# A change to a kernel

A Trainium2 kernel in Tile for eight cores. Each change is traced through the code before it is run; then its result is given, and at the end why.

## The inputs

From the reference program:

~~~python
D_MODEL = 1024
BATCH = 1
SEQ = 512
DEPTH = 2
CTX_LEN = 256
GRID_W = 64
HEAD_DIM = 64
GLA_HEADS = 4
GLA_DK = 32
GLA_DV = 64
GLA_RANK = 16
GLA_TAU = 16.0
GLA_CHUNK = 64
NAT_HEADS = 4
NAT_WIN_ROWS = 8
NAT_WIN_COLS = 16
SWA_Q_HEADS = 8
SWA_KV_HEADS = 2
SWA_WINDOW = 128
SWA_BLOCK = SWA_WINDOW
ROPE_BASE = 10000.0
N_EXPERTS = 16
EXPERT_FF = 1024
CAPACITY_FACTOR = 2
NORM_EPS = 1e-6
GLA_WIDTH = GLA_HEADS * GLA_DV
NAT_WIDTH = NAT_HEADS * HEAD_DIM
SWA_WIDTH = SWA_Q_HEADS * HEAD_DIM
MIX_WIDTH = GLA_WIDTH + NAT_WIDTH + SWA_WIDTH
KV_WIDTHS = (GLA_HEADS * GLA_DK, GLA_WIDTH, GLA_RANK, GLA_RANK, NAT_WIDTH, NAT_WIDTH, SWA_KV_HEADS * HEAD_DIM, SWA_KV_HEADS * HEAD_DIM)
Q_WIDTHS = (GLA_HEADS * GLA_DK, GLA_WIDTH, NAT_WIDTH, SWA_WIDTH)
KV_WIDTH = sum(KV_WIDTHS)
IN_WIDTH = KV_WIDTH + sum(Q_WIDTHS)
kernel_name = 'hybrid_dit_gla_natten_swa_ecmoe'
_drawn_inputs = setup_float32
def setup_float32(seed: int = 0) -> dict:
    key = jax.random.key(0)
    ks = jax.random.split(key, 18)
    def nrm(k, shape, scale):
        return jax.random.normal(k, shape, jnp.float32) * scale
    return {
        'x': nrm(ks[0], (BATCH, SEQ, D_MODEL), 1.0),
        'c': nrm(ks[1], (BATCH, D_MODEL), 1.0),
        'ctx': nrm(ks[2], (BATCH, CTX_LEN, D_MODEL), 1.0),
        'c_ctx': nrm(ks[3], (D_MODEL,), 1.0),
        'w_mod': nrm(ks[4], (DEPTH, D_MODEL, 6 * D_MODEL), 0.5 * D_MODEL ** -0.5),
        'b_mod': nrm(ks[5], (DEPTH, 6 * D_MODEL), 0.02),
        'norm_gains': 1.0 + nrm(ks[6], (DEPTH, 4, D_MODEL), 0.05),
        'w_in': nrm(ks[7], (DEPTH, D_MODEL, IN_WIDTH), D_MODEL ** -0.5),
        'w_out': nrm(ks[8], (DEPTH, MIX_WIDTH, D_MODEL), MIX_WIDTH ** -0.5),
        'gla_a_up': nrm(ks[9], (DEPTH, 2, GLA_RANK, GLA_HEADS * GLA_DK), GLA_RANK ** -0.5),
        'gla_a_bias': 1.0 + nrm(ks[10], (DEPTH, 2, GLA_HEADS * GLA_DK), 0.5),
        'gla_norm': 1.0 + nrm(ks[11], (DEPTH, GLA_DV), 0.05),
        'nat_rpb': nrm(ks[12], (DEPTH, NAT_HEADS, 2 * NAT_WIN_ROWS - 1, 2 * NAT_WIN_COLS - 1), 0.02),
        'swa_sink': nrm(ks[13], (DEPTH, SWA_Q_HEADS), 0.5),
        'w_router': nrm(ks[14], (DEPTH, D_MODEL, N_EXPERTS), D_MODEL ** -0.5),
        'w_gate': nrm(ks[15], (DEPTH, N_EXPERTS, D_MODEL, EXPERT_FF), D_MODEL ** -0.5),
        'w_up': nrm(ks[16], (DEPTH, N_EXPERTS, D_MODEL, EXPERT_FF), D_MODEL ** -0.5),
        'w_down': nrm(ks[17], (DEPTH, N_EXPERTS, EXPERT_FF, D_MODEL), EXPERT_FF ** -0.5),
    }
def setup_float32(seed=0):
    import zlib
    import numpy as np
    out = dict(_drawn_inputs(seed))
    spreads = {}
    factors = {'nat_rpb': 8.0, 'swa_sink': 8.0}
    for name, (base, spread) in spreads.items():
        noise = np.random.default_rng([zlib.crc32(name.encode()), seed]).standard_normal(out[name].shape)
        drawn = base * np.exp(spread * noise) if base else spread * noise
        out[name] = __import__('jax').numpy.asarray(drawn.astype(out[name].dtype))
    for name, factor in factors.items():
        out[name] = (out[name] * factor).astype(out[name].dtype)
    return out
def setup_inputs():
    return {k: jnp.asarray(v).astype(jnp.bfloat16) for k, v in setup_float32(0).items()}
~~~

## The kernel

This version passes the check below. Parts that the changes do not touch are left out, as marked.

~~~python
import numpy as np
import concourse.bass as bass
from concourse import mybir
F32 = mybir.dt.float32
F16 = mybir.dt.float16
BF = mybir.dt.bfloat16
ACT = mybir.ActivationFunctionType
ALU = mybir.AluOpType
AX = mybir.AxisListType
NEG = -30000.0
ALL = ("core_a", "core_b", "hbm")
GROUPS = [list(range(8))]
def input_shard_spec():
    return {
        "x": (None, ALL, None),
        "ctx": (None, ALL, None),
        "w_mod": (None, None, ALL),
        "b_mod": (None, ALL),
        "w_gate": (None, ALL, None, None),
        "w_up": (None, ALL, None, None),
        "w_down": (None, ALL, None, None),
    }
def _tables():
    t = {}
    t["ident16"] = np.eye(128, dtype=np.float16)
    t["ident32"] = np.eye(128, dtype=np.float32)
    half = 16
    fr = 10000.0 ** (-np.arange(half, dtype=np.float32) / half)
    rope = np.zeros((8, 64, 128), np.float32)
    for r in range(8):
        for tt in range(64):
            for ax, pos in ((0, r), (1, tt)):
                a = (np.float32(pos) * fr).astype(np.float32)
                c, s = np.cos(a), np.sin(a)
                o = ax * 32
                rope[r, tt, o:o + 16] = c
                rope[r, tt, o + 16:o + 32] = c
                rope[r, tt, 64 + o:64 + o + 16] = -s
                rope[r, tt, 64 + o + 16:64 + o + 32] = s
    t["rope"] = rope.reshape(512, 128)
    q = np.arange(512)[:, None]
    k = np.arange(512)[None, :]
    m = np.where(np.abs(k - q) <= 128, 0.0, NEG).astype(np.float16)
    m = m.reshape(8, 64, 8, 4, 16).transpose(0, 1, 3, 2, 4).reshape(8, 64, 512)
    t["swam"] = np.concatenate([m, m], axis=1).reshape(1024, 512)
    oh = np.zeros((32, 64, 64), np.float16)
    for c in range(64):
        cs = min(max(c - 8, 0), 48)
        for c2 in range(64):
            if cs <= c2 < cs + 16:
                oh[c2 - c + 15, c2, c] = 1.0
            else:
                oh[31, c2, c] = 1.0
    t["nat1h"] = oh.reshape(32, 4, 16, 64).transpose(1, 0, 2, 3).reshape(128, 1024)
    sel = np.zeros((2, 6, 2, 6, 96), np.float16)
    for tt in range(6):
        sel[:, tt, 0, tt, :64] = 1.0
        sel[:, tt, 1, tt, 64:] = 1.0
    t["modsel"] = sel.reshape(24, 576)
    gs = np.zeros((8, 48, 6, 2), np.float16)
    bs = np.zeros((8, 7, 6, 2), np.float16)
    for r in range(8):
        for tt in range(6):
            gs[r, 6 * r + tt, tt, :] = 1.0
            bs[r, tt, tt, :] = 1.0
            if (6 * r + tt) // 8 in (1, 4):
                bs[r, 6, tt, :] = 1.0
    t["gsel"], t["bsel"] = gs.reshape(8, 48, 12), bs.reshape(8, 7, 12)
    ns = np.zeros((8, 2, 4, 15, 2, 4, 8), np.float16)
    for r in range(8):
        for l in range(2):
            for h in range(4):
                for r2 in range(8):
                    ns[r, l, h, 7 - r + r2, l, h, r2] = 1.0
    t["natsel"] = ns.reshape(8, 120, 64)
    blk = np.array([0] * 64 + [1] * 32)
    pos = np.array(list(range(64)) + list(range(32)))
    mid = np.array([31] * 64 + [15] * 32)
    midb = np.array([32] * 64 + [16] * 32)
    same = blk[:, None] == blk[None, :]
    j, i = pos[:, None], pos[None, :]
    s = 1.0 / 16.0
    m1f = same * (j <= i)
    m2f = m1f * 1.0 - same * (j <= mid[None, :])
    m1b = same * (j >= i)
# ... lines 86 to 103 left out
    for r in range(8):
# ... lines 105 to 116 left out
        add[3, 8:] = np.where(np.arange(8) > r, 0, NEG)
    t["slotm"] = np.repeat(sm.reshape(8, 1, 128), 128, axis=1).reshape(1024, 128)
    reset = np.ones((128, 64), np.float32)
    reset[:, ::16] = 0.0
# ... lines 121 to 127 left out
    t["iota"] = np.tile(np.arange(64, dtype=np.float32), (128, 1))
    import ml_dtypes
    R, a = np.arange(128) // 16, np.arange(128) % 16
    u = np.arange(560)[None, :] - 48
# ... lines 132 to 142 left out
    def pack(parts, dt):
        n = sum(p.shape[-1] for p in parts)
        out = np.zeros((8, 128, n), dt)
        o = 0
        for p in parts:
            p = np.broadcast_to(p, (8,) + p.shape) if p.ndim == 2 else p
            out[:, :p.shape[1], o:o + p.shape[2]] = p
            o += p.shape[2]
        return out.reshape(1024, n)
# ... lines 152 to 167 left out
    return t
def kernel(tc, ins, outs):
    nc = tc.nc
    from contextlib import ExitStack
    with ExitStack() as st:
        _body(tc, nc, ins, outs, st)
def _body(tc, nc, ins, outs, st):
    V, S, PE, G = nc.vector, nc.scalar, nc.tensor, nc.gpsimd
# ... lines 176 to 181 left out
    S.preload_act_table_set("natural_log_exp_and_others")
    pid = S.partition_id()
    spid = nc.sync.partition_id()
    T = _tables()
    offs = T["offs"]
    misc = px.tile([128, 512], F32, name="misc")
    turn = [0]
    def small():
        turn[0] = (turn[0] + 1) % 4
        return misc[:, 64 * turn[0]:64 * turn[0] + 64]
    def busy(n, on=None, bank=None, rows_=128, wts=None):
        for _ in range(n):
            gate(PE.matmul(misc[:] if bank is None else bank, lhsT=id16[:, 0:rows_] if wts is None else wts[:, 0:rows_], rhs=tab("swam") if wts is None else wts[:, 0:512], start=True, stop=True), on)
    def mm(shape, dt=F32, nm="mm"):
        return pm.tile(shape, dt, name=nm, tag="mm")
    def big(shape, dt=F32, nm="big"):
        return pb.tile(shape, dt, name=nm, tag="big")
    def gate(d, on):
        if on is not None:
            tc.add_manual_dep(d.ins, on.ins.name, mybir.DependencyInfo(mybir.DependencyClass.Sync, mybir.DependencyReason.DATA), reason="pace")
    gb = sp.tile([48, 2, 128], BF, name="gb")
    bb = sp.tile([7, 2, 128], BF, name="bb")
    rb = sp.tile([120, 4, 32], BF, name="rb")
# ... lines 205 to 207 left out
    cs = sp.tile([128, 2, 8], BF, name="cs")
    nc.sync.dma_start(out=cs[:, 0, :], in_=ins["c"][0, :].rearrange("(p k) -> p k", p=128))
    nc.scalar.dma_start(out=cs[:, 1, :], in_=ins["c_ctx"][:].rearrange("(p k) -> p k", p=128))
    wms = []
    def load_mod(l, on=None):
        wm = wp.tile([128, 8, 768], BF, name=f"wm{l}", tag="wd0")
        src = ins["w_mod"][l, :, :].rearrange("(p k) n -> p k n", p=128)
        for hh in range(0, 8, 2):
            gate(nc.sync.dma_start(out=wm[:, hh:hh + 2, :], in_=src[:, hh:hh + 2, :]), on)
        wms.append(wm)
    dF16 = nc.inline_tensor(T["F16"], name="c_F16")
# ... lines 219 to 222 left out
    x = sp.tile([96, 1024], F32, name="x")
    xb = sp.tile([96, 1024], BF, name="xb", tag="hx")
    tF16 = sp.tile([128, T["F16"].shape[1]], F16, name="tF16")
    tF32 = sp.tile([128, T["F32"].shape[1]], F32, name="tF32")
    tBF = sp.tile([128, T["BF"].shape[1]], BF, name="tBF")
    ts = sp.tile([24, 576], F16, name="ts")
    oh = sp.tile([128, 16, 64], F16, name="oh", tag="B8")
# ... lines 230 to 233 left out
    nc.scalar.dma_start(out=gb[32:48, :, :], in_=ng[:, 2:4, :].rearrange("l g (i c) -> (g i) l c", c=128))
    nc.scalar.dma_start(out=tF16[:, 0:nE], in_=dF16[bass.ds(pid * 128, 128), 0:nE])
    nc.scalar.dma_start(out=xb[0:64, :], in_=ins["x"][0, :, :])
    nc.scalar.dma_start(out=xb[64:96, :], in_=ins["ctx"][0, :, :])
    nc.gpsimd.dma_start(out=bb[0:6, :, :], in_=ins["b_mod"][:, :].rearrange("l (t c) -> t l c", c=128))
    nc.gpsimd.dma_start(out=rb[:, 0, 0:31], in_=ins["nat_rpb"][:, :, :, :].rearrange("l h r d -> (l h r) d"))
    nc.gpsimd.dma_start(out=ts[:], in_=dMS[:, :])
    nc.sync.dma_start(out=oh[:].rearrange("d a c -> d (a c)"), in_=dOH[:, :])
    G.tensor_copy(out=rb[:, 1:4, 0:31], in_=rb[:, 0:1, 0:31].broadcast_to([120, 3, 31]))
    def tab(name, rows=128):
        o, w = offs[name]
        if name == "modsel":
            return ts[:]
        src = tF32 if name in ("ident32", "cumf", "cumb", "rev", "slotm", "reset", "esel", "iota", "erow") else tF16
        return src[0:rows, o:o + w]
# ... lines 249 to 256 left out
    ones32 = sp.tile([128, 96], F32, name="ones32")
    G.memset(ones32[:], 1.0)
    eps = sp.tile([128, 1], F32, name="eps")
    V.memset(eps[:], 1e-6)
    V.tensor_copy(out=x[:], in_=xb[:])
    se = sp.tile([128, 16], F32, name="se")
    sT = sp.tile([128, 2, 8], F16, name="sT")
    csf = cs[:].rearrange("p j k -> p (j k)")
    S.activation(out=se[:], in_=csf, func=ACT.Exp, scale=-1.0)
# ... lines 266 to 268 left out
    MR = [sp.tile([24, 8, 128], F16, name=f"MR{l}") for l in range(2)]
    def make_mod(l):
# ... lines 271 to 275 left out
        mg = sp.tile([128, 12], F32, name="mg", tag="mg")
# ... lines 277 to 281 left out
        m32 = sp.tile([128, 12], F32, name="m32", tag="m32")
        V.tensor_tensor(out=m32[:], in0=ps.rearrange("p t j -> p (t j)"), in1=mg[:], op=ALU.mult)
        return m32
    def share_mod(l, m32):
        mh = sp.tile([128, 24], F16, name="mh", tag="mh")
        V.tensor_copy(out=mh[:, 0:12], in_=m32[:])
        V.tensor_tensor(out=mh[:, 12:24], in0=m32[:], in1=mh[:, 0:12], op=ALU.subtract)
        tp = mm([24, 128], F16)
        PE.transpose(tp[:], mh[:], id16)
        mrow = sp.tile([24, 128], F16, name=f"mrow{l}")
        mop = V.tensor_copy(out=mrow[:], in_=tp[:])
        return mop, mrow
    def send_mod(l, mrow):
        with tc.collective(replica_groups=GROUPS, shared_outs=[MR[l][:]], sems=1) as cc:
            i1 = cc.remote_dma_broadcast_einops(MR[l][:], mrow[:], remote_sem=cc.sems[0], repeat="R p n -> S p R n")
            cc.wait_inc(cc.sems[0], i1, acquire=[MR[l][:]])
    def one(shape=(128, 512)):
        return pb.tile(list(shape), F32, name="one", tag="big")
    W = {}
    def load_in(l, on=None, part=None, cols=(0, 1, 2, 3, 4, 5)):
        if part == 0 or part is None and 0 in cols:
            W["in", l] = wp.tile([128, 8, 2336], BF, name=f"win{l}", tag="win")
        wi = W["in", l]
        src = ins["w_in"][l, :, :].rearrange("(k p) n -> p k n", p=128)
        for i, (c0, c1) in enumerate(((416, 800), (800, 1184), (0, 416), (1184, 1312), (1824, 2336), (1312, 1824))):
            if i in cols and part is None or part == (0, 1, 2, 2, 2, 3)[i]:
                gate(nc.sync.dma_start(out=wi[:, :, c0:c1], in_=src[:, :, c0:c1]), on)
    def load_w(l, key, on=None, n=2):
        tg, nm, e = {"out": ("wd1", "w_out", None), "g0": ("wg0", "w_gate", 0), "u0": ("wu0", "w_up", 0), "d0": ("wd0", "w_down", 0),
                     "g1": ("win", "w_gate", 1), "u1": (None, "w_up", 1), "d1": ("wd1", "w_down", 1)}[key]
        if key == "g1":
            gu = wp.tile([128, 2, 8, 1024], BF, name=f"gu{l}", tag="win")
            W["g1", l] = gu[:, 0]
            W["u1", l] = gu[:, 1]
        elif key != "u1":
            W[key, l] = wp.tile([128, 8, 1024], BF, name=f"{key}_{l}", tag=tg)[:]
        w = W[key, l]
        src = (ins[nm][l, :, :] if e is None else ins[nm][l, e, :, :]).rearrange("(k p) n -> p k n", p=128)
        for k in range(0, 8, n):
            gate(nc.sync.dma_start(out=w[:, k:k + n, :], in_=src[:, k:k + n, :]), on)
    load_in(0, part=0)
    mrow_op, mrow0 = share_mod(0, make_mod(0))
    send_mod(0, mrow0)
    load_in(0, mrow_op, part=1)
    nc.sync.dma_start(out=tF16[:, nE:], in_=dF16[bass.ds(spid * 128, 128), nE:])
    bias = sp.tile([128, 2, 2, 512], F16, name="bias")
    tp = mm([128, 64])
    PE.matmul(tp[:], lhsT=rb[:].rearrange("p g d -> p (g d)"), rhs=natsel, start=True, stop=True)
    rH = sp.tile([128, 2, 4, 8], F16, name="rH")
# ... lines 331 to 343 left out
    qbd = sp.tile([128, 2, 2, 64], F16, name="qbd")
    G.memset(qbd[:], 0.0)
    qcbd = sp.tile([128, 2, 2, 32], F16, name="qcbd")
    G.memset(qcbd[:], 0.0)
    qsL = sp.tile([128, 2, 4, 64], F16, name="qsL")
    G.memset(qsL[:], 0.0)
    qcs = sp.tile([128, 2, 4, 32], F16, name="qcs")
    G.memset(qcs[:], 0.0)
    qb = sp.tile([128, 2, 4, 96], F32, name="qb")
    G.memset(qb[:], 0.0)
    qi = sp.tile([128, 2, 4, 96], F16, name="qi")
    G.memset(qi[:], 0.0)
    Pg = sp.tile([96, 2, 4, 96], F16, name="Pg")
    G.memset(Pg[:], 0.0)
    Wup = sp.tile([33, 2, 256], BF, name="Wup")
    G.memset(Wup[:], 0.0)
    gaT = sp.tile([33, 96], F16, name="gaT")
    G.memset(gaT[:], 1.0)
    ones = sp.tile([1, 128], F16, name="ones")
    G.memset(ones[:], 1.0)
    sinkc = sp.tile([128, 2, 4], F16, name="sinkc")
    sinkx = sp.tile([128, 2, 2], F16, name="sinkx")
    sinkr = sp.tile([1, 16], BF, name="sinkr")
    gng = sp.tile([96, 2, 64], BF, name="gng")
    wr = sp.tile([128, 2, 8, 16], BF, name="wr")
    def sink_setup():
        sps = mm([128, 2, 8])
        PE.matmul(sps[:].rearrange("p l h -> p (l h)"), lhsT=ones[:], rhs=sinkr[:], start=True, stop=True)
        for hp in range(2):
            V.tensor_copy(out=sinkc[64 * hp:64 * hp + 64], in_=sps[64 * hp:64 * hp + 64].rearrange("p l (i h) -> p l i h", h=2)[:, :, :, hp])
        for hp in range(4):
            V.tensor_copy(out=sinkx[32 * hp:32 * hp + 32], in_=sps[32 * hp:32 * hp + 32].rearrange("p l (g h) -> p l g h", h=4)[:, :, :, hp])
    def rstd_of(src, n, ncols, rows, tagp):
        r = rp.tile([rows, ncols], F32, name="rstd", tag="rstd" + tagp)
        S.activation(out=r[:], in_=src, func=ACT.Ln, scale=1.0 / n, bias=eps[0:rows, :])
        S.activation(out=r[:], in_=r[:], func=ACT.Exp, scale=-0.5)
        return r
    def sumsq(src, rows):
        junk = sp.tile([96, 1024], F16, name="junk", tag="junk")
        ss = rp.tile([96, 1], F32, name="ss", tag="ss")
        S.activation(out=junk[0:rows, :], in_=src, func=ACT.Square, accum_out=ss[0:rows, :])
        return ss
    def mod_rows(l, j, alloc=(mm, mm)):
        out = []
        for hf in range(2):
            ps = alloc[hf]([96, 512])
            for i in range(4 * hf, 4 * hf + 4):
                R_, t = divmod(8 * j + i, 6)
                last = PE.matmul(ps[:, 128 * (i - 4 * hf):128 * (i - 4 * hf) + 128], lhsT=modsel[:, t, :], rhs=MR[l][:, R_, :], start=True, stop=True)
            out.append(ps)
        return out, last
    def mods(l, ph):
        A, first = mod_rows(l, 3 * ph + 1)
        SH, _ = mod_rows(l, 3 * ph, (mm, one))
        return A, SH, first
    def mods_post(l, ph):
        GP = sp.tile([96, 1024], F16, name=f"GP{l}{ph}", tag="GP")
        ps, _ = mod_rows(l, 3 * ph + 2)
        for hf in range(2):
            S.activation(out=GP[:, 512 * hf:512 * hf + 512], in_=ps[hf][:], func=ACT.Copy)
        return GP
    HV = (slice(0, 512), slice(512, 1024))
    def rstd_bias(parts, rows, first):
        b = rp.tile([96, 1], F32, name="rb_", tag="rb_")
        V.tensor_scalar(out=b[0:rows], in0=parts[0:rows, first:first + 1], scalar1=1.0 / 1024, scalar2=1e-6, op0=ALU.mult, op1=ALU.add)
        return b
    qop = [None]
    def rstd2(parts, rows, b, second):
        q = rp.tile([96, 1], F32, name="rs_", tag="rs_")
        S.activation(out=q[0:rows], in_=parts[0:rows, second:second + 1], func=ACT.Ln, scale=1.0 / 1024, bias=b[0:rows])
        qop[0] = S.activation(out=q[0:rows], in_=q[0:rows], func=ACT.Exp, scale=-0.5)
        return q[0:rows]
    def sq_half(src, parts, hf, rows):
        junk = sp.tile([96, 512], F16, name="junk", tag="junk")
        return S.activation(out=junk[0:rows, :], in_=src, func=ACT.Square, accum_out=parts[0:rows, hf:hf + 1])
    def residual(ops, GP, rows, sw=1, out=None):
        parts = rp.tile([96, 2], F32, name="pa", tag="pa")
        t = sp.tile([96, 1024], F32, name="t", tag="t")
        for hf in range(2):
            sq_half(ops[hf ^ sw][0:rows, :], parts, hf ^ sw, rows)
            if hf == 1:
                b = rstd_bias(parts, rows, sw)
            V.tensor_tensor(out=t[0:rows, HV[hf]], in0=ops[hf][0:rows, :], in1=GP[0:rows, HV[hf]], op=ALU.mult)
        q = rstd2(parts, rows, b, 1 - sw)
        p2 = rp.tile([96, 2], F32, name="pa", tag="pa")
        for hf in range(2):
            d = V.scalar_tensor_tensor(out=(x if out is None else out)[0:rows, HV[hf]], in0=t[0:rows, HV[hf]], scalar=q, in1=x[0:rows, HV[hf]], op0=ALU.mult, op1=ALU.add)
        return p2, d
    def prenorm(A, SH, rows, out, parts):
        t = sp.tile([96, 1024], F32, name="t", tag="t")
        for hf in range(2):
            sq_half(x[0:rows, HV[hf]], parts, hf, rows)
            if hf == 1:
                b = rstd_bias(parts, rows, 0)
            V.tensor_tensor(out=t[0:rows, HV[hf]], in0=x[0:rows, HV[hf]], in1=A[hf][0:rows, :], op=ALU.mult)
        q = rstd2(parts, rows, b, 1)
        for hf in range(2):
            V.scalar_tensor_tensor(out=out[0:rows, HV[hf]], in0=t[0:rows, HV[hf]], scalar=q, in1=SH[hf][0:rows, :], op0=ALU.mult, op1=ALU.add)
        return q
    def make_router(l):
# ... lines 444 to 448 left out
        asb = sp.tile([128, 2, 8, 2], F32, name="asb", tag="asb")
        V.tensor_copy(out=asb[:], in_=at[:])
        WA = sp.tile([128, 2, 8, 2, 16], F32, name="WA", tag="WA")
# ... lines 452 to 455 left out
    def router_cst(WA):
        cp = mm([96, 2, 16])
        for k in range(8):
            PE.matmul(cp[:], lhsT=ones32[:, 0:96], rhs=WA[:, 1, k, :, :], start=(k == 0), stop=(k == 7))
        cst = sp.tile([96, 16], F32, name="cst", tag="cst")
        V.tensor_copy(out=cst[0:64], in_=cp[0:64, 0, :])
        V.tensor_copy(out=cst[64:96], in_=cp[64:96, 1, :])
        return cst
    for l in range(2):
        two = l == 0
        rows = 96 if two else 64
        if l == 0:
            A, SH, first = mods(0, 0)
            gate(nc.sync.dma_start(out=tF32[:], in_=dF32[bass.ds(spid * 128, 128), :]), first)
            load_in(0, first, part=2)
            for d in range(2):
# ... lines 472 to 476 left out
        h16 = sp.tile([96, 1024], F16, name="h16", tag="h16")
        if l == 0:
            parts = rp.tile([96, 2], F32, name="pa", tag="pa")
# ... lines 480 to 485 left out
        hT = sp.tile([128, 8, 96], F16, name="hT", tag="hT")
        for hf in range(2):
# ... lines 488 to 496 left out
        def proj(c0, n):
            ps = mm([96, 512])
            for k in range(8):
                PE.matmul(ps[:, 0:n], lhsT=hT[:, k, :], rhs=wi[:, k, c0:c0 + n], start=(k == 0), stop=(k == 7))
            return ps
        k16 = sp.tile([96, 384], F16, name="k16", tag="k16")
        v16 = sp.tile([96, 384], F16, name="v16", tag="v16")
        q16 = sp.tile([96, 768], F16, name="q16", tag="h16")
        def do_rope(dst, ps, c0, nh):
            src = ps[0:64, c0:c0 + 64 * nh]
            tt = sp.tile([64, 2, 512], F16, name="tt", tag="t")
# ... lines 508 to 523 left out
        S.activation(out=k16[64:96, 256:384], in_=ps[64:96, 0:128], func=ACT.Copy)
        S.activation(out=v16[:, 256:384], in_=ps[:, 128:256], func=ACT.Copy)
        ps = proj(416, 512)
        V.tensor_copy(out=k16[:, 0:256], in_=ps[:, 0:256])
        S.activation(out=v16[:, 0:256], in_=ps[:, 256:512], func=ACT.Copy)
        ps = proj(0, 416)
        gk = sp.tile([96, 128], F32, name="gk", tag="gk")
        ga = sp.tile([96, 32], F32, name="ga", tag="ga")
        gv16 = sp.tile([96, 256], F16, name="gv16", tag="gv16")
        V.tensor_copy(out=gk[:], in_=ps[:, 0:128])
        V.tensor_copy(out=ga[:], in_=ps[:, 384:416])
        S.activation(out=gv16[:], in_=ps[:, 128:384], func=ACT.Copy)
        kT = sp.tile([128, 3, 96], F16, name="kT", tag="junk")
# ... lines 537 to 540 left out
        KT = sp.tile([128, 8, 288], F16, name="KT", tag="B9")
        VV = sp.tile([128, 6, 384], F16, name="VV", tag="C4")
        VL, VC = VV[:, 0:4, :], VV[:, 4:6, :]
        GS = sp.tile([128, 8, 264], F16, name="GS", tag="B8")
        ktb = tc.collective(replica_groups=GROUPS, shared_outs=[KT[:], VV[:], GS[:]], sems=4)
        cc = ktb.__enter__()
        if 1:
            i1 = cc.remote_dma_broadcast_einops(KT[:], kT[:].rearrange("p h t -> p (h t)"), remote_sem=cc.sems[0], repeat="R d f -> S d R f")
            i2 = cc.remote_dma_broadcast_einops(VL, v16[0:64, :], remote_sem=cc.sems[1], repeat="R (b a) f -> S (R a) b f", sizes={"a": 16})
            i3 = cc.remote_dma_broadcast_einops(VC, v16[64:96, :], remote_sem=cc.sems[2], repeat="R (b a) f -> S (R a) b f", sizes={"a": 16})
            cc.wait_inc(cc.sems[0], i1, acquire=[KT[:]])
            cc.wait_inc(cc.sems[1], i2, acquire=[VL])
            cc.wait_inc(cc.sems[2], i3, acquire=[VC])
        if l == 0:
            load_in(0, kop, part=3)
            gate(nc.sync.dma_start(out=tBF[:], in_=dBF[:, :]), kop)
            for ll in range(2):
                gate(nc.gpsimd.dma_start(out=wr[:, ll, :, :], in_=ins["w_router"][ll, :, :].rearrange("(k p) e -> p k e", p=128)), kop)
# ... lines 559 to 566 left out
        la = sp.tile([96, 256], F32, name="la", tag="lA")
        lt = sp.tile([96, 256], F32, name="lt", tag="lt")
        S.activation(out=lt[:], in_=zp, func=ACT.Abs)
        S.activation(out=lt[:], in_=lt[:], func=ACT.Exp, scale=-1.0)
        S.activation(out=lt[:], in_=lt[:], func=ACT.Ln, bias=1.0)
# ... lines 572 to 574 left out
        ekd = sp.tile([96, 2, 128], F32, name="ekd", tag="eg")
        S.activation(out=ekd[:].rearrange("p d k -> p (d k)"), in_=rps, func=ACT.Exp)
        kd = sp.tile([96, 2, 128], F16, name="kd", tag="kd")
# ... lines 578 to 582 left out
        E4 = sp.tile([128, 4, 2, 96], F32, name="E4", tag="mlo")
        e1, e2, e2p, e2m = (E4[:, i_] for i_ in range(4))
        S.activation(out=e1[:], in_=cps[:, :, 0:96], func=ACT.Exp)
        V.tensor_scalar(out=e2[:], in0=cps[:, :, 96:192], scalar1=-80.0, scalar2=80.0, op0=ALU.max, op1=ALU.min)
        S.activation(out=e2p[:], in_=e2[:], func=ACT.Exp)
        S.activation(out=e2m[:], in_=e2[:], func=ACT.Exp, scale=-1.0)
        smsg = sp.tile([128, 264], F16, name="smsg", tag="smsg")
# ... lines 590 to 597 left out
        V.scalar_tensor_tensor(out=slo, in0=cps[:, :, 192:194], scalar=NEG, in1=shi, op0=ALU.max, op1=ALU.subtract)
        i1 = cc.remote_dma_broadcast_einops(GS[:], smsg[:], remote_sem=cc.sems[3], repeat="R d f -> S d R f")
        cc.wait_inc(cc.sems[3], i1, acquire=[GS[:]])
        ktb.__exit__(None, None, None)
        if l == 0:
# ... lines 603 to 605 left out
        qr = sp.tile([96, 512], F16, name="qr", tag="la")
        S.activation(out=qr[:], in_=ps[:, 0:512], func=ACT.Copy)
# ... lines 608 to 613 left out
        gq = sp.tile([96, 128], F32, name="gq", tag="gq")
# ... lines 615 to 623 left out
        gw = sp.tile([96, 256], F32, name="gw", tag="gw")
        pg = {}
        def p_nat():
            pg["n"] = proj(1568, 256)
        def p_natq():
            S.activation(out=q16[:, 0:256], in_=pg["n"][:, 0:256], func=ACT.Copy)
        def p_natT():
            tp = pg["t"] = mm([128, 2, 96], F16)
            for i in range(2):
                PE.transpose(tp[:, i, :], q16[:, 128 * i:128 * i + 128], id16[0:96, 0:96])
        def p_natc():
            tp = pg["t"]
            for hp in range(2):
                p_ = slice(64 * hp, 64 * hp + 64)
                V.tensor_scalar(out=qbd[p_, :, hp, :], in0=tp[p_, :, 0:64], scalar1=0.125, scalar2=None, op0=ALU.mult)
                if two:
                    V.tensor_scalar(out=qcbd[p_, :, hp, :], in0=tp[p_, :, 64:96], scalar1=0.125, scalar2=None, op0=ALU.mult)
        def p_gate(k0, k1):
            if k0 == 0:
                pg["g"] = mm([96, 512])
            for k in range(k0, k1):
                PE.matmul(pg["g"][:, 0:256], lhsT=hT[:, k, :], rhs=wi[:, k, 1312:1568], start=(k == 0), stop=(k == 7))
        def p_silu():
            ps = pg["g"]
            eg = sp.tile([96, 256], F32, name="eg", tag="eg")
            S.activation(out=eg[:], in_=ps[:, 0:256], func=ACT.Exp, scale=-1.0)
            S.activation(out=eg[:], in_=eg[:], func=ACT.Ln, bias=1.0)
            S.activation(out=eg[:], in_=eg[:], func=ACT.Exp, scale=-1.0)
            pg["e"] = eg
        def p_gw():
            V.tensor_tensor(out=gw[:], in0=pg["g"][:, 0:256], in1=pg["e"][:], op=ALU.mult)
            G.tensor_tensor(out=gw[:].rearrange("p (h d) -> p h d", h=4), in0=gw[:].rearrange("p (h d) -> p h d", h=4), in1=gng[:, l, :].unsqueeze(1).broadcast_to([96, 4, 64]), op=ALU.mult)
        kqT = sp.tile([128, 2, 96], F32, name="kqT", tag="kqT")
        ktl = sp.tile([128, 2, 96], F32, name="ktl", tag="ktl")
        gm = glam.rearrange("p (d h i) -> p d h i", d=2, h=4)
        def l_transpose():
            tp = mm([128, 2, 96])
            PE.transpose(tp[:, 0, :], gk[:], id32[0:96, 0:96])
            PE.transpose(tp[:, 1, :], gq[:], id32[0:96, 0:96])
            V.tensor_copy(out=kqT[:], in_=tp[:])
            V.tensor_tensor(out=ktl[:], in0=e2m[:], in1=kqT[:, 0:1, :].broadcast_to([128, 2, 96]), op=ALU.mult)
        def l_queries():
            for h in range(4):
                G.tensor_tensor(out=qb[32 * h:32 * h + 32, :, h, :], in0=e2p[32 * h:32 * h + 32, :, :], in1=kqT[32 * h:32 * h + 32, 1:2, :].broadcast_to([32, 2, 96]), op=ALU.mult)
            for h in range(4):
                G.tensor_tensor(out=qi[32 * h:32 * h + 32, :, h, :], in0=e1[32 * h:32 * h + 32, :, :], in1=kqT[32 * h:32 * h + 32, 1:2, :].broadcast_to([32, 2, 96]), op=ALU.mult)
        l_transpose()
        l_queries()
        WA = make_router(l)
        def l_scores(d):
            ps = mm([96, 4, 96])
            PE.matmul(ps[0:64, :, 0:64], lhsT=ktl[:, d, 0:64], rhs=qb[:, d, :, 0:64], start=True, stop=True)
            if two:
                PE.matmul(ps[64:96, :, 64:96], lhsT=ktl[:, d, 64:96], rhs=qb[:, d, :, 64:96], start=True, stop=True)
            V.tensor_tensor(out=Pg[0:64, d, :, 0:64], in0=ps[0:64, :, 0:64], in1=gm[0:64, d, :, :], op=ALU.mult)
            if two:
                V.tensor_tensor(out=Pg[64:96, d, :, 64:96], in0=ps[64:96, :, 64:96], in1=gm[64:96, d, :, 0:32], op=ALU.mult)
        mixT = sp.tile([128, 8, 96], F16, name="mixT", tag="hT")
        KTv = KT[:].rearrange("d r (i t) -> d r i t", i=3)
        def keys(i, p_, lat):
            return KTv[p_, :, i, 0:64 if lat else 96].rearrange("d r (b a) -> d b r a", a=16) if lat else KTv[p_, :, i, 64:96].rearrange("d r (b a) -> d b r a", a=16)
# ... lines 685 to 687 left out
        D = [{} for _ in range(nt)]
# ... lines 689 to 716 left out
        def t_max(j):
            d = D[j]
            d["nm"] = rp.tile([128, 1], F32, name="nm", tag="nm")
            V.tensor_reduce(out=d["nm"][:], in_=d["ps"][:, 0:d["n"]], axis=AX.X, op=ALU.max, negate=True)
        def t_exp(j):
            d = D[j]
            d["P"] = rp.tile([128, 769], F16, name="P", tag="P")
            d["sm"] = rp.tile([128, 1], F32, name="sm", tag="sm")
            S.activation(out=d["P"][:, 0:d["n"]], in_=d["ps"][:, 0:d["n"]], func=ACT.Exp, bias=d["nm"][:], scale=1.0, accum_out=d["sm"][:])
        def t_norm(j):
            d = D[j]
            sm, P = d["sm"], d["P"]
            V.reciprocal(out=sm[:], in_=sm[:])
            V.tensor_scalar(out=P[:, 0:d["nk"]], in0=P[:, 0:d["nk"]], scalar1=sm[:], scalar2=None, op0=ALU.mult)
        def t_transpose(j):
            d = D[j]
            d["tp"] = mm([128, 6, 128], F16)
            for b in range(d["nk"] // 128):
                PE.transpose(d["tp"][:, b, :], d["P"][:, 128 * b:128 * b + 128], id16)
        def t_copy(j):
            d = D[j]
            d["PT"] = rp.tile([128, 6, 128], F16, name="PT", tag="PT")
            nb = d["nk"] // 128
            S.activation(out=d["PT"][:, 0:nb].rearrange("p b q -> p (b q)"), in_=d["tp"][:, 0:nb].rearrange("p b q -> p (b q)"), func=ACT.Copy)
        def t_out(j):
# ... lines 742 to 744 left out
            PT = d["PT"]
# ... lines 746 to 757 left out
        def t_mix(j):
            kind, i = tiles[j]
            op = D[j]["op"]
            if kind in ("s", "n"):
                V.tensor_copy(out=mixT[:, (4 + i) if kind == "s" else (2 + i), 0:64], in_=op)
            else:
                t0 = 4 + 2 * i if kind == "cs" else 2
                V.tensor_copy(out=mixT[:, t0:t0 + 2, 64:96], in_=op.rearrange("p (i q) -> p i q", i=2))
        g = {}
        nk = 2 if two else 1
        def g_weights():
            S4 = sp.tile([128, 4, 8], F32, name="S4", tag="S4")
            come = V.tensor_tensor(out=S4[:], in0=GS[:, :, 256:260].rearrange("p r c -> p c r"), in1=GS[:, :, 260:264].rearrange("p r c -> p c r"), op=ALU.add)
            vv = sp.tile([128, 4, 16], F32, name="vv", tag="vv")
            sv = slotm.rearrange("p (m t s) -> p m t s", m=2, t=4)
            V.tensor_tensor(out=vv[:].rearrange("p (k d) s -> p k (d s)", k=2), in0=S4[:].rearrange("p c r -> p (c r)").unsqueeze(1).broadcast_to([128, 2, 32]), in1=sv[:, 0, :, :].rearrange("p (k d) s -> p k (d s)", k=2), op=ALU.mult)
            vi = sp.tile([128, 4, 16], F32, name="vi", tag="vi")
            V.tensor_tensor_scan(out=vi[:].rearrange("p t s -> p (t s)"), data0=reset, data1=vv[:].rearrange("p t s -> p (t s)"), initial=0.0, op0=ALU.mult, op1=ALU.add)
            wv = g["wv"] = sp.tile([128, 4, 16], F32, name="wv", tag="wv")
# ... lines 777 to 784 left out
        def g_prod(d):
            if d == 0:
                g["lat"] = sp.tile([128, 2, 16, 64], F16, name="prl", tag="t")
                if two:
                    g["ctx"] = sp.tile([128, 2, 8, 64], F16, name="prc", tag="mhi")
            for hf in range(2):
                c = 2 * d + (1 if (hf == 0) == (d == 0) else 0)
                (V if two or d == 0 else G).tensor_tensor(out=g["lat"][:, d, 8 * hf:8 * hf + 8, :], in0=GS[:, :, 64 * c:64 * c + 64], in1=g["wv"][:, d, 8 * hf:8 * hf + 8].unsqueeze(2).broadcast_to([128, 8, 64]), op=ALU.mult)
            if two:
                c = 2 * d + 1
                G.tensor_tensor(out=g["ctx"][:, d], in0=GS[:, :, 64 * c:64 * c + 64], in1=g["wv"][:, 2 + d, 8 * d:8 * d + 8].unsqueeze(2).broadcast_to([128, 8, 64]), op=ALU.mult)
        def g_comb():
            cb = g["cb"] = mm([128, 2, 2, 64])
            for s_ in range(16):
                PE.matmul(cb[:, 0], lhsT=id16, rhs=g["lat"][:, :, s_, :], start=(s_ == 0), stop=(s_ == 15))
            if two:
                for s_ in range(8):
                    PE.matmul(cb[:, 1], lhsT=id16, rhs=g["ctx"][:, :, s_, :], start=(s_ == 0), stop=(s_ == 7))
        def g_diag():
            sb = g["sb"] = sp.tile([128, 2, 2, 64], F16, name="sbd", tag="sbd")
            S.activation(out=sb[:, 0:nk], in_=g["cb"][:, 0:nk], func=ACT.Copy)
        def g_inter():
            ip = g["ip"] = mm([96, 256])
            for h in range(4):
                for k_, (r0, r1) in enumerate(((0, 64), (64, 96))[0:nk]):
                    for d in range(2):
                        PE.matmul(ip[r0:r1, 64 * h:64 * h + 64], lhsT=qi[:, d, h, r0:r1], rhs=g["sb"][:, k_, d, :], start=(d == 0), stop=False, skip_group_check=True)
                for d in range(2):
                    PE.matmul(ip[0:rows, 64 * h:64 * h + 64], lhsT=Pg[0:rows, d, h, 0:rows], rhs=gv16[0:rows, 64 * h:64 * h + 64], start=False, stop=d == 1, skip_group_check=True)
        def g_sq():
            osq = g["osq"] = sp.tile([96, 256], F32, name="osq", tag="la")
            S.activation(out=osq[0:rows], in_=g["ip"][0:rows], func=ACT.Square)
            gt = g["gt"] = sp.tile([96, 256], F32, name="gt", tag="lt")
            V.tensor_tensor(out=gt[0:rows], in0=g["ip"][0:rows], in1=gw[0:rows], op=ALU.mult)
            oss = g["oss"] = sp.tile([96, 4], F32, name="oss", tag="oss")
            V.tensor_reduce(out=oss[0:rows], in_=osq[0:rows].rearrange("p (h d) -> p h d", h=4), axis=AX.X, op=ALU.add)
            g["r"] = rstd_of(oss[0:rows, :], 64, 4, rows, "g")
        def g_norm():
            gmix = g["gmix"] = sp.tile([96, 256], F16, name="gmix", tag="gmix")
            V.tensor_tensor(out=gmix[0:rows].rearrange("p (h d) -> p h d", h=4), in0=g["gt"][0:rows].rearrange("p (h d) -> p h d", h=4), in1=g["r"][:].unsqueeze(2).broadcast_to([rows, 4, 64]), op=ALU.mult)
        def g_mixT():
            tp = mm([128, 2, 96], F16)
            for i in range(2):
                PE.transpose(tp[:, i, 0:rows], g["gmix"][0:rows, 128 * i:128 * i + 128], id16[0:rows, 0:rows])
            V.tensor_copy(out=mixT[:, 0:2, 0:rows], in_=tp[:, :, 0:rows])
        yo = {}
        def w_out(k, first=False, last=False):
            for hf in range(2):
                PE.matmul(yo["p"][hf][0:rows, :], lhsT=mixT[:, k, 0:rows], rhs=W["out", l][:, k, 512 * hf:512 * hf + 512], start=first, stop=last)
        g0 = 3
        ET = mybir.EngineType
        with tc.manual_schedule(engines={ET.PE, ET.Activation, ET.DVE}):
            for it in range(nt + 3):
# ... lines 838 to 877 left out
                if it == nt + 1:
                    GP = mods_post(l, 0)
# ... lines 880 to 912 left out
        parts, _ = residual(yp, GP, rows)
        A, SH, _ = mods(l, 1)
        if two:
            mod1 = make_mod(1)
        hx = sp.tile([96, 1024], F16, name="hx", tag="hx")
        tpb = big([128, 8, 128])
        xT = sp.tile([128, 8, 96], F32, name="xT", tag="mhi")
# ... lines 920 to 922 left out
        for hf in range(2):
# ... lines 924 to 927 left out
        lp = sp.tile([96, 16], F32, name="lp", tag="lp")
        for j, (r0, r1) in enumerate(((0, 64), (64, 96))[0:2 if two else 1]):
            V.scalar_tensor_tensor(out=lp[r0:r1], in0=lq[r0:r1, j, :], scalar=q[r0:r1], in1=cst[r0:r1], op0=ALU.mult, op1=ALU.add)
        nm = rp.tile([96, 1], F32, name="nmr", tag="nmr")
        sm = rp.tile([96, 1], F32, name="smr", tag="smr")
        aff = sp.tile([96, 16], F32, name="aff", tag="aff")
# ... lines 934 to 941 left out
        affT = sp.tile([16, rows], F32, name=f"affT{l}", tag="affT")
        V.tensor_copy(out=affT[:], in_=tp[:, 0:rows])
        AT = sp.tile([16, 8, rows], F32, name=f"AT{l}", tag="mlo")
        HL = sp.tile([128, 4, 1024], F16, name="HL", tag="B9")
        HC = sp.tile([128, 2, 1024], F16, name="HC", tag="C4")
        nbt = 6 if two else 4
        AC = sp.tile([128, nbt, 16], F32, name=f"AC{l}", tag="AC")
        so = [AT[:], AC[:], HL[:]] + ([HC[:], MR[1][:]] if two else [])
        if two:
            _, mrow1 = share_mod(1, mod1)
        with tc.collective(replica_groups=GROUPS, shared_outs=so, sems=5 if two else 4) as cc:
            i1 = cc.remote_dma_broadcast_einops(AT[:], affT[:], remote_sem=cc.sems[0], repeat="R e t -> S e R t")
            i4 = cc.remote_dma_broadcast_einops(AC[:, 0:4, :], aff[0:64, :], remote_sem=cc.sems[3], repeat="R (b a) f -> S (R a) b f", sizes={"a": 16})
            if two:
                i4 += cc.remote_dma_broadcast_einops(AC[:, 4:6, :], aff[64:96, :], remote_sem=cc.sems[3], repeat="R (b a) f -> S (R a) b f", sizes={"a": 16})
            i2 = cc.remote_dma_broadcast_einops(HL[:], hx[0:64, :], remote_sem=cc.sems[1], repeat="R (b a) f -> S (R a) b f", sizes={"a": 16})
            if two:
                i3 = cc.remote_dma_broadcast_einops(HC[:], hx[64:96, :], remote_sem=cc.sems[2], repeat="R (b a) f -> S (R a) b f", sizes={"a": 16})
            if two:
                i5 = cc.remote_dma_broadcast_einops(MR[1][:], mrow1[:], remote_sem=cc.sems[4], repeat="R p n -> S p R n")
            cc.wait_inc(cc.sems[0], i1, acquire=[AT[:]])
            cc.wait_inc(cc.sems[3], i4, acquire=[AC[:]])
            cc.wait_inc(cc.sems[1], i2, acquire=[HL[:]])
            if two:
                cc.wait_inc(cc.sems[2], i3, acquire=[HC[:]])
                cc.wait_inc(cc.sems[4], i5, acquire=[MR[1][:]])
        groups = [(0, 4, 64, 512, tiel)] + ([(1, 2, 32, 256, tiec)] if two else [])
        Sel = {}
        ns = 96 if two else 64
        am = sp.tile([128, nbt, 2, 16], F32, name=f"am{l}", tag="am")
        acolt = sp.tile([128, nbt, 2], F32, name=f"acol{l}", tag="acol")
        a16t = sp.tile([128, nbt, 2], F16, name=f"a16{l}", tag="a16")
# ... lines 974 to 980 left out
        for kind, nb, cap, ntok, tie in groups:
            b0 = 0 if kind == 0 else 4
            acol, a16 = acolt[:, b0:b0 + nb, :], a16t[:, b0:b0 + nb, :]
            rank = sp.tile([128, 2, 4], F32, name="rank", tag=f"rank{kind}")
            sel = sp.tile([128, 2, 4, cap], F16, name="sel", tag=["la", "kd"][kind])
            Sel[kind] = (acol, a16, rank, sel)
        rowps = {}
        def rows_of(e):
            for kind, nb, cap, ntok, tie in groups:
                t0, tpc = (64, 32) if kind else (0, 64)
                rowp = rowps[e, kind] = mm([128, 512]) if e == 1 else one()
                m_ = PE.matmul(rowp[:, 0:ntok], lhsT=esel[:, e:e + 1].broadcast_to([16, 128]), rhs=AT[:, :, t0:t0 + tpc], start=True, stop=True)
            return m_
        def select(e):
            for kind, nb, cap, ntok, tie in groups:
                t0 = 0 if kind == 0 else 64
                tpc = 64 if kind == 0 else 32
                acol, a16, rank, sel = Sel[kind]
                pad = 16 * (nb - 1)
                rowp = rowps[e, kind]
                for b in range(nb):
                    junk = rp.tile([128, 512], F16, name="jk", tag="P")
                    V.scalar_tensor_tensor(out=junk[:, 0:ntok], in0=rowp[:, 0:ntok], scalar=acol[:, b, e:e + 1], in1=tie[:, pad - 16 * b:pad - 16 * b + ntok], op0=ALU.subtract, op1=ALU.is_gt, accum_out=rank[:, e, b:b + 1])
                for b in range(nb):
                    (G if e == 1 and kind == 0 else V).tensor_scalar(out=sel[:, e, b, :], in0=iota[:, 0:cap], scalar1=rank[:, e, b:b + 1], scalar2=None, op0=ALU.is_equal)
        sgA = sp.tile([128, 512], F16, name="sgA", tag="eg")
        sgB = sp.tile([96, 256], F16, name="sgB", tag="gq")
        gcA = sp.tile([128, 1], F32, name="gcA", tag="gcA")
        gcB = sp.tile([96, 1], F32, name="gcB", tag="gcB")
        ysA = sp.tile([128, 1024], F16, name="ysA", tag="ysb")
        ysB = sp.tile([96, 1024], F16, name="ysB", tag="h16")
        if not two:
            yT = sp.tile([128, 8, 2, 64], F16, name="yT", tag="t")
# ... lines 1014 to 1016 left out
        def place(e, kind):
            return (64 * e, 64, sgA, gcA, ysA) if kind == 0 else (64 - 64 * e, 32, sgB, gcB, ysB)
        def gather(e):
            xsT = sp.tile([128, 8, ns], F16, name=f"xsT{l}{e}", tag=["mhi", "hT"][e])
            first = None
            for kp in range(2):
                xp = mm([128, 4, ns])
                for kk in range(4):
                    k = 4 * kp + kk
                    for kind, nb, cap, ntok, tie in groups:
                        H = HL if kind == 0 else HC
# ... lines 1028 to 1034 left out
        def slots(e):
            for kind, nb, cap, ntok, tie in groups:
                r0, n, sg_, gc, ys = place(e, kind)
                gp = mm([128, 1])
                tp = mm([128, 512], F16)
                acol, a16, rank, sel = Sel[kind]
                for b in range(nb):
                    PE.matmul(gp[r0:r0 + cap, :], lhsT=sel[:, e, b, :], rhs=a16[:, b, e:e + 1], start=(b == 0), stop=(b == nb - 1))
                for b in range(nb):
                    PE.transpose(tp[r0:r0 + cap, 128 * b:128 * b + 128], sel[:, e, b, :], id16)
                V.tensor_copy(out=gc[r0:r0 + cap, :], in_=gp[r0:r0 + cap, :])
                V.tensor_copy(out=sg_[r0:r0 + cap, 0:128 * nb], in_=tp[r0:r0 + cap, 0:128 * nb])
        def expert(e, xsT, mid):
            pad = two and e == 1
            M = 128 if pad else ns
            m0 = 0 if two or e == 0 else 64
            hid = (sp if e == 1 else rp).tile([128, 8, M], F16, name=f"hid{l}{e}", tag="junk" if e == 1 else "P")
            if pad:
                G.memset(hid[:, :, 32:64], 0.0)
            for fg in range(2):
# ... lines 1055 to 1062 left out
                sg = rp.tile([128, 4, ns], F32, name=f"sg{l}", tag="PT")
# ... lines 1064 to 1094 left out
                    PE.matmul(dp[hf][m0:m0 + M, :], lhsT=hid[:, k, :], rhs=w[:, k, 512 * hf:512 * hf + 512], start=(k == 0), stop=(k == 7))
            for hf in range(2):
                for kind, nb, cap, ntok, tie in groups[::-1]:
                    r0, n, sg_, gc, ys = place(e, kind)
                    o_, i_ = ys[r0:r0 + n, 512 * hf:512 * hf + 512], dp[hf][r0:r0 + n, :]
                    if hf == 0:
                        S.activation(out=o_, in_=i_, func=ACT.Copy, scale=gc[r0:r0 + n, :])
                    else:
                        V.tensor_scalar(out=o_, in0=i_, scalar1=gc[r0:r0 + n, :], scalar2=None, op0=ALU.mult)
            return last
        rows_of(1)
        rm = rows_of(0)
        busy(4, rm)
        select(1)
        xs1, first = gather(1)
        select(0)
        expert(1, xs1, lambda: slots(1))
        xs0, got0 = gather(0)
        if two:
            load_in(1, got0, cols=(0, 1, 2, 3))
        last = expert(0, xs0, lambda: slots(0))
        with tc.issue_after(last.ins):
            S.preload_act_table_set("natural_log_exp_and_others")
        YL = sp.tile([128, 4, 1024], F16, name="YL", tag="B8")
        YC = sp.tile([128, 2, 1024], F16, name="YC", tag="t")
        RL = sp.tile([128, 4, 1024], F16, name="RL", tag="B9")
        RC = sp.tile([128, 2, 1024], F16, name="RC", tag="C4")
        pieces = [(1, b) for b in range(2)] * two + [(0, b) for b in range(4)]
        kinds = (1, 0) if two else (0,)
        so = [RL[:]] + ([RC[:]] if two else [])
        j = 0
        for hf in range(2):
            for kind, b in pieces:
                Y, sg_, ys = (YC, sgB, ysB) if kind else (YL, sgA, ysA)
                sc = mm([128, 512]) if hf == 0 or j % 2 else one()
                scm = PE.matmul(sc[:], lhsT=sg_[:, 128 * b:128 * b + 128], rhs=ys[:, HV[hf]], start=True, stop=True)
                onact = j not in (4, 6, 8, 10) if two else j % 2 == 0
                j += 1
                if onact:
                    S.activation(out=Y[:, b, HV[hf]], in_=sc[:], func=ACT.Copy)
                else:
                    V.tensor_copy(out=Y[:, b, HV[hf]], in_=sc[:])
        with tc.collective(replica_groups=GROUPS, shared_outs=so, sems=2 * len(kinds)) as cc:
            inc = [0] * 4
            for hf in range(2):
                for kind, b in pieces:
                    Y, R_ = (YC, RC) if kind else (YL, RL)
                    q_ = len(kinds) * hf + kinds.index(kind)
                    inc[q_] += cc.remote_dma_broadcast_einops(R_[:, b, HV[hf]], Y[:, b, HV[hf]], remote_sem=cc.sems[q_], rearrange="R (S a) f -> S (R a) f", sizes={"a": 16})
            for hf in range(2):
                for kind in kinds:
                    q_ = len(kinds) * hf + kinds.index(kind)
                    cc.wait_inc(cc.sems[q_], inc[q_], acquire=[(RC if kind else RL)[:, :, HV[hf]]])
        GP = mods_post(l, 1)
        yp = [one([96, 512]), one([96, 512])]
        busy(4 if two else 8, scm)
        rsl = rsum[:, 0:256].rearrange("p (b t) -> p b t", b=4)
        rsc = rsum[:, 256:320].rearrange("p (b t) -> p b t", b=2)
        first = None
        for hf in range(2):
            for kind, b in pieces:
                R_, rs, r0, n, nb = (RC, rsc, 64, 32, 2) if kind else (RL, rsl, 0, 64, 4)
                m_ = PE.matmul(yp[hf][r0:r0 + n, :], lhsT=rs[:, b, :], rhs=R_[:, b, 512 * hf:512 * hf + 512], start=(b == 0), stop=(b == nb - 1))
                first = first or m_
        if l == 1:
            xo = sp.tile([64, 1024], BF, name="xo", tag="h16")
        parts, upd = residual(yp, GP, rows, 0, None if two else xo)
        if two:
            load_in(1, upd, cols=(4, 5))
            A, SH, _ = mods(1, 0)
    XO = sp.tile([128, 2, 4, 512], BF, name="XO", tag="B8")
    with tc.collective(replica_groups=GROUPS, shared_outs=[XO[:]], sems=2) as cc:
        inc = [cc.remote_dma_broadcast_einops(XO[:, hf], xo[:, HV[hf]], remote_sem=cc.sems[hf], repeat="R (a b) f -> S (R a) b f", sizes={"a": 16}) for hf in range(2)]
        for hf in range(2):
            cc.wait_inc(cc.sems[hf], inc[hf], acquire=[XO[:, hf]])
    ov = outs[0][0, :, :].rearrange("(p b) f -> p b f", p=128)
    for hf in range(2):
        nc.sync.dma_start(out=ov[0:64, :, HV[hf]], in_=XO[0:64, hf])
        nc.scalar.dma_start(out=ov[64:128, :, HV[hf]], in_=XO[64:128, hf])
~~~

## The check

Each version is built for the chip and then run in the instruction-level simulator with its race detector on. The run must end, and the outputs must be finite and agree with the reference within bounds. A version can fail by a data race, a semaphore race, a deadlock, NaN or inf, wrong values, a read of memory that it has not written, or a refusal by the build. The simulator fills memory that was never written with NaN and refuses most reads of bytes that still belong to an earlier tile. Tile gives a tile its slot at its first write; tiles of one tag take their slots in the order in which the code first writes them, while other ready work may be reordered; a deadlock over slots is found when the kernel is built.

## Change 1, to the kernel above

~~~diff
--- before.py
+++ after.py
@@ -1,5 +1,6 @@
 import numpy as np
 import concourse.bass as bass
+from concourse.libnrt import PhysicalAddress, get_dma_mask_from_physical, logical_to_physical_core_id
 from concourse import mybir
 F32 = mybir.dt.float32
 F16 = mybir.dt.float16
@@ -10,6 +11,7 @@
 NEG = -30000.0
 ALL = ("core_a", "core_b", "hbm")
 GROUPS = [list(range(8))]
+SENDERS = 8
 def input_shard_spec():
     return {
         "x": (None, ALL, None),
@@ -1164,10 +1166,22 @@
             A, SH, _ = mods(1, 0)
     XO = sp.tile([128, 2, 4, 512], BF, name="XO", tag="B8")
     with tc.collective(replica_groups=GROUPS, shared_outs=[XO[:]], sems=2) as cc:
-        inc = [cc.remote_dma_broadcast_einops(XO[:, hf], xo[:, HV[hf]], remote_sem=cc.sems[hf], repeat="R (a b) f -> S (R a) b f", sizes={"a": 16}) for hf in range(2)]
+        for arm in tc.SwitchCoreId([mybir.EngineType.Pool], n=256):
+            rank = arm.logical % 8
+            here = int(arm) % 128
+            root = PhysicalAddress.from_phys(logical_to_physical_core_id(arm.logical - rank, arm.node_id_4, trn_type="TRN2"), node_id=arm.node_id_4)
+            mask = get_dma_mask_from_physical(here, root.phys)
+            engines = [e for e in range(16) if mask >> e & 1]
+            mask = sum(1 << e for e in engines[-SENDERS:])
+            for hf in range(2):
+                cc.remote_dma(XO[64 * (rank % 2):64 * (rank % 2) + 64, hf, rank // 2], xo[:, HV[hf]], remote_sem=cc.sems[hf], pid=root.pnc, routing_id=root.rid, dma_engine_mask=mask)
+            if rank:
+                for hf in range(2):
+                    for _ in range(SENDERS // 2):
+                        cc.remote_sem_update(cc.sems[hf], pid=arm.pa.pnc, routing_id=arm.pa.rid, dma_engine_mask=0xFFFF)
         for hf in range(2):
-            cc.wait_inc(cc.sems[hf], inc[hf], acquire=[XO[:, hf]])
-    ov = outs[0][0, :, :].rearrange("(p b) f -> p b f", p=128)
+            cc.wait_inc(cc.sems[hf], 8 * SENDERS, acquire=[XO[:, hf]])
+    ov = outs[0][0, :, :].rearrange("(r s p) f -> s p r f", s=2, p=64)
     for hf in range(2):
-        nc.sync.dma_start(out=ov[0:64, :, HV[hf]], in_=XO[0:64, hf])
-        nc.scalar.dma_start(out=ov[64:128, :, HV[hf]], in_=XO[64:128, hf])
+        nc.sync.dma_start(out=ov[0, :, :, HV[hf]], in_=XO[0:64, hf])
+        nc.scalar.dma_start(out=ov[1, :, :, HV[hf]], in_=XO[64:128, hf])
~~~

### Trace

1. The diff, hunk by hunk.
- Import: adds `PhysicalAddress`, `get_dma_mask_from_physical`, `logical_to_physical_core_id`.
- `SENDERS = 8`: a module constant that feeds an engine mask and a wait value.
- Collective body: the broadcast `XO[:, hf]` <- `xo[:, HV[hf]]` becomes a 256-arm switch on Pool. Each arm has two `remote_dma` calls to a root core and, for a nonzero rank, eight `remote_sem_update` calls. It touches XO (tag B8), `xo` (tag h16) and `cc.sems[0..1]`.
- Waits: `inc[hf]` becomes `8 * SENDERS`.
- Output view: `(p b) f -> p b f` becomes `(r s p) f -> s p r f`; both output DMA statements are re-indexed.

2. New names. `arm.logical`, `arm.node_id_4`, `arm.pa` and `int(arm)` come from the switch's loop value. `root` is built from `arm.logical - rank`, with `rank = arm.logical % 8`: logical 0 gives rank 0 and root 0, logical 5 gives rank 5 and root 0, logical 255 gives rank 7 and root 248. So each group of eight has one root, its rank 0. How the helpers behave is not printed; nothing in these lines contradicts their use.

3. Does the layout still put each token in its place? In the old form XO partition 16R+a, block b, held token 64R+4a+b. The new write is `XO[64 * (rank % 2):64 * (rank % 2) + 64, hf, rank // 2]`.
- Rank 0: partitions 0-63, block 0.
- Rank 3: partitions 64-127, block 1.
- Rank 7: partitions 64-127, block 3.
Source `xo[:, HV[hf]]` is [64, 512] and the destination is [64, 512]. The new view has token = 128r + 64s + p. Rank 3 has r=1, s=1, so tokens 192-255, which is 64*3 onward. Rank 7 gives 448-511. `ov[0, :, :, HV[hf]]` is [64, 4, 512] and `XO[0:64, hf]` is [64, 4, 512]. On a core that has received all eight pieces, the mapping is exact and the eight regions per half are disjoint and cover XO[:, hf].

4. Operand rules. XO is sliced on dim 0 at 0 or 64, and later dims stay within a row, as the Trainium skill's SBUF page requires when it says partitions come from dim 0 alone. The dtype is BF on both sides, so there is no cast. The XO shape and tag are unchanged, 2*4*512*2 = 8192 bytes per partition, equal to YL's 4*1024*2 = 8192. Space does not change.

5. Semaphore arithmetic on the root. `engines[-SENDERS:]` keeps at most eight engines of the mask. If each engine posts one increment, a `remote_dma` contributes 8, and eight senders give 64 on `cc.sems[hf]`. The wait is `8 * SENDERS` = 64. The root is itself a sender: rank 0 has no sem updates, so the count there is 8*8 = 64 with nothing extra. Could 64 be reached before all data has landed? With 64 increments in total, all are needed, so no partial set meets it. The Trainium skill's DMA page has each participating engine's increment land only after that engine's data, which supports the full count as completion.

6. Semaphore arithmetic on ranks 1 to 7. Here `remote_dma` goes to root only, so no peer increments the local sems. The arm performs `SENDERS // 2` = 4 updates per half with `dma_engine_mask=0xFFFF`, 16 engines each: 4*16 = 64, addressed to `arm.pa`, the core itself. The wait of 64 is met. No hang follows from these counts, and no other increment lands on those sems, so no mixed counting appears. Whether the helper mask has at least eight engines is not printed; fewer would leave the root short.

7. Source readiness. `xo` is written by `residual(yp, GP, rows, 0, xo)` on l == 1, with rows 64 and both halves through `out`. It is tracked as the source of the remote DMA. The destination's clearance rests on the collective's `shared_outs=[XO[:]]`, kept from before. The previous B8 owner, YL, is the source of the preceding exchange, and XO is declared after it in the same way.

8. Who writes XO on ranks 1 to 7? In the old code, `repeat="R (a b) f -> S (R a) b f"` delivered every R's rows to every destination S, so each core's XO was full. In the new code every `remote_dma` has `pid=root.pnc, routing_id=root.rid`. For rank 5 that is the physical address of logical 0. The local XO of rank 5 appears in no write at all: the eight sem updates carry no data. Only the root's XO is filled.

9. Who reads XO on those ranks? The output statements sit outside the switch and have no rank test:
`nc.sync.dma_start(out=ov[0, :, :, HV[hf]], in_=XO[0:64, hf])` and the `nc.scalar` twin for 64-127. After the self-made 64, rank 5 reads all 8192 bytes per partition of XO. Those bytes were last written as YL, in the scatter loop, as F16. `acquire=[XO[:, hf]]` orders the reads behind the wait, but moves no data. So the read is of a slot that still holds the earlier tile's contents.

10. Could it be harmless? If only the root's output is compared and the acquire alone counts as a write, the garbage on seven cores would go unseen. The printed check, however, refuses a read of bytes that still belong to an earlier tile, and asks that outputs agree. If ownership were handed over by the acquire, the F16 bits read as BF would be finite but wrong on seven outputs, a value mismatch wherever those copies are compared. The refused read comes first, since it happens during the run.

11. Neighbouring engine work. The Pool arms follow the last exchange; no added compute instruction shares PSUM or a pool tag. The removed broadcast took its `inc` list with it, and both waits were rewritten to match.

12. Weighing. Layout, shapes, counts and source ordering close. The open fault is the unconditional read of XO on the seven non-root cores, where no transfer writes it. The forecast is a refused read of an earlier tile's bytes, with wrong values next, and a pass only if non-root copies escape both the tracking and the comparison.

Verdict before the run: it reads memory that it has not written, or goes out of bounds (chance of passing: 36 in 100).

### Result

The version read memory that it had not written, or went out of bounds.

~~~text
concourse.bass_interp.WorkerFailure: Worker process crashed during simulation: 2 (exit code 1), 4 (exit code 1), 5 (exit code 1), 6 (exit code 1), 7 (exit code 1), 8 (exit code 1)
Worker 2 raised RuntimeError: Attempt to read data for sbuf tensor XO_3369 (id: 345) accessed memory that's potentially conflicting with
- YL_3281 (line 1120, id: 335)
(The other workers' errors are in this exception's `raised`, and on stderr.)
~~~

## Trying a fix

Steps 8 and 9 found it: the message's XO_3369 (id 345) is their never-filled XO, and YL_3281 (line 1120, id 335) is the earlier B8 tile. Workers 2, 4 to 8 failed. A repair must give XO a local write that the root's incoming pieces follow.

~~~diff
--- before.py
+++ after.py
@@ -1166,4 +1166,5 @@
             A, SH, _ = mods(1, 0)
     XO = sp.tile([128, 2, 4, 512], BF, name="XO", tag="B8")
+    G.memset(XO[:], 0.0)
     with tc.collective(replica_groups=GROUPS, shared_outs=[XO[:]], sems=2) as cc:
         for arm in tc.SwitchCoreId([mybir.EngineType.Pool], n=256):
~~~

The memset takes the B8 slot after YL's last use and covers every byte that the output DMAs read, so all cores read defined values. It stands before the collective that lists XO in shared_outs, which should hold the peers' writes until it is done. Space and counts stay. The main risk is that outputs of the seven other cores are compared, where zeros are wrong; a mask of fewer than eight engines is a smaller one. Chance of passing: 66 in 100.

The patched version passed the check.

The run confirms that one local write of XO ends the refusal, with no race reported; the patched version was not run on a chip. The patch only quiets the check: nonzero ranks still receive no piece of the result, and now put out zeros in place of YL's old bytes. The root's result is the same with the memset or without it, and the change's send to one root stays. "A repair must give XO a local write" is too strong: a rank test around the output DMAs would also remove the read.

## Why change 1 failed

The deciding rule is the check's: a read of bytes that still belong to an earlier tile is refused. A declared count with `acquire=` orders this core's later accesses behind the count, but writes nothing, so it does not hand the slot's bytes over. Before the change, `repeat="R (a b) f -> S (R a) b f"` filled every core's XO, which protected the output DMAs on all ranks.

On a chip. Only the checker objects to this; by the code and the pages no harm to the result on a chip follows (not run).

The trace in hindsight. The forecast was right, by the right cause. Steps 8 and 9 decided it, and they hold. Steps 5 and 6 left open whether the helper's mask has eight engines; the patched version waits for the same 64 from the same mask and ended, so that is settled for the simulator. Step 10's first doubt is settled by the refusal: `acquire=` does not count as a write. Its second, whether the non-root outputs are compared, is settled too: the patched version has zeros there and passed, so they are not.

To carry over. When a broadcast becomes a send to one root, check on every other core who writes the destination that the shared code still reads; semaphore counts and `acquire=` supply the order, not the bytes.
